# A change to a kernel

A Trainium2 kernel in raw Bass. Each change is traced through the code before it is run; then its result is given, and at the end why.

## The inputs

From the reference program:

~~~python
D_MODEL = 1024
BATCH = 1
SEQ = 512
DEPTH = 2
CHUNK = 64
Q_BLOCK = 128
NORM_EPS = 1e-5
NEG_INF = -1e30
MAX_POS_OFFSET = 4096
MLA_HEADS = 6
MLA_NOPE = 64
MLA_ROPE = 32
MLA_V = 64
MLA_Q_RANK = 256
MLA_KV_RANK = 128
MLA_WIDTH = MLA_HEADS * MLA_V
ROPE_THETA = 10000.0
SSM_GROUPS = 24
SSM_CH = 16
SSM_STATE = 64
SSM_WIDTH = SSM_GROUPS * SSM_CH
STEP_MIN = 1e-3
STEP_MAX = 1e-1
SB_HEADS = 4
SB_DIM = 64
SB_WIDTH = SB_HEADS * SB_DIM
MIX_WIDTH = MLA_WIDTH + SSM_WIDTH + SB_WIDTH
IN_WIDTHS = (MLA_Q_RANK, MLA_KV_RANK, MLA_ROPE, SSM_WIDTH, SB_WIDTH, SB_WIDTH, SB_WIDTH)
IN_WIDTH = MLA_Q_RANK + MLA_KV_RANK + MLA_ROPE + SSM_WIDTH + 3 * SB_WIDTH
MEM_LEN = 256
MEM_HEADS = 4
MEM_HEAD_DIM = D_MODEL // MEM_HEADS
PEER_HEADS = 8
PEER_N_KEYS = 128
PEER_EXPERTS = PEER_N_KEYS * PEER_N_KEYS
PEER_TOPK = 16
PEER_KEY_DIM = 128
PEER_BLOCK = 128
DN_ALPHA = (2 * DEPTH) ** 0.25
DN_BETA = (8 * DEPTH) ** -0.25
kernel_name = 'hybrid_mla_s5_stickbreak_peer_deepnorm'
~~~

The reference program's inputs, by name, type and shape:

~~~text
x: float32 [1, 512, 1024]
mem: float32 [1, 256, 1024]
positions: int32 [1, 512]
w_in: float32 [2, 1024, 1568]
g_cq: float32 [2, 256]
g_ckv: float32 [2, 128]
w_uq: float32 [2, 256, 576]
w_ukv: float32 [2, 128, 768]
ssm_lam_re: float32 [2, 24, 64]
ssm_lam_im: float32 [2, 24, 64]
ssm_log_step: float32 [2, 24]
ssm_b_re: float32 [2, 24, 64, 16]
ssm_b_im: float32 [2, 24, 64, 16]
ssm_c_re: float32 [2, 24, 16, 64]
ssm_c_im: float32 [2, 24, 16, 64]
ssm_d: float32 [2, 24, 16]
w_glu: float32 [2, 384, 384]
b_glu: float32 [2, 384]
g_mix: float32 [2, 1024]
w_out: float32 [2, 1024, 1024]
ln_mix_g: float32 [2, 1024]
ln_mix_b: float32 [2, 1024]
w_mq: float32 [2, 1024, 1024]
w_mkv: float32 [2, 1024, 2048]
w_mo: float32 [2, 1024, 1024]
ln_mem_g: float32 [2, 1024]
ln_mem_b: float32 [2, 1024]
w_pq: float32 [2, 1024, 2048]
peer_sub_keys: float32 [2, 8, 2, 128, 128]
peer_u: float32 [2, 16384, 1024]
peer_v: float32 [2, 16384, 1024]
ln_ffn_g: float32 [2, 1024]
ln_ffn_b: float32 [2, 1024]
~~~

## The kernel

This version passes the check below. Parts that the changes do not touch are left out, as marked.

~~~python
import math
from contextlib import ExitStack
import numpy as np
from concourse import bass, mybir
F32 = mybir.dt.float32
F16 = mybir.dt.float16
I32 = mybir.dt.int32
U32 = mybir.dt.uint32
ACT = mybir.ActivationFunctionType
ALU = mybir.AluOpType
AX = mybir.AxisListType
P = 128
D, SEQ, DEPTH = 1024, 512, 2
KT, NT = D // P, SEQ // P
# ... lines 15 to 18 left out
BH, BD = 4, 64
# ... lines 20 to 66 left out
def split_high(m, act, r, k, slot=None, used=None):
# ... lines 68 to 70 left out
    m.nc.scalar.activation(m.wh[:, slot, :], m.wf[:, k, :], ACT.Copy, scale=WS).then_inc(m.high_done, 1)
# ... lines 72 to 81 left out
def project(m, out, slot, xh, xl, n, order=range(KT), part=slice(0, KT), ready=None):
    wh, wl = (w[:, slot, :].rearrange("p (k c) -> p k c", k=KT) for w in (m.wh, m.wl))
    for i, k in enumerate(order[part]):
# ... lines 85 to 90 left out
def project_rows(m, outs, slot, xh, xl):
    wh, wl = (w[:, slot, :].rearrange("p (k c) -> p k c", k=KT) for w in (m.wh, m.wl))
    for b, out in enumerate(outs):
# ... lines 94 to 127 left out
def ln_act_sd(m, act, n, bank_var):
# ... lines 129 to 131 left out
    m.nc.scalar.activation(m.rs[:, 1, :], m.rs[:, 0, :], ACT.Exp, scale=-0.5).then_inc(n.sd, 1)
# ... lines 133 to 228 left out
def half_act_sd(m, act, n, bank_var, h):
# ... lines 230 to 233 left out
    m.nc.scalar.activation(m.rs[:, 1, half(h)], m.rs[:, 0, half(h)], ACT.Exp, scale=-0.5).then_inc(n.sd, 1)
# ... lines 235 to 317 left out
def setup(nc, m, a):
    x = a.x.rearrange("(k p) t -> p k t", p=P)
    with nc.Block() as block:
# ... lines 321 to 330 left out
        def _(pool):
            nc.gpsimd.memset(m.ones[:, :], 1.0)
            nc.gpsimd.memset(m.full[:, :], -1.0)
            nc.gpsimd.memset(m.rows[:, 0:1], 0.0)
            nc.gpsimd.memset(m.rows[:, 1:2], float(EB * PK))
# ... lines 336 to 344 left out
            for out, src, op, base, step_, cm, fill in (
                    (m.ident, m.ones, ALU.is_equal, 0, -1, 1, 0.0),
                    (m.tri, m.full, ALU.is_ge, 0, -1, 1, 0.0),
# ... lines 348 to 361 left out
        def _(act):
            for f in range(KT):
                act.wait_ge(m.s_x[f * X_PIECES // KT], 16)
                nc.scalar.activation(m.xh[:, f, :], m.xT[:, f, :], ACT.Copy, scale=XS).then_inc(m.yh_done, 1)
# ... lines 366 to 373 left out
    TT, OP = nc.vector.tensor_tensor, ALU
# ... lines 375 to 383 left out
    TT, OP = nc.vector.tensor_tensor, ALU
# ... lines 385 to 404 left out
    TT, OP = nc.vector.tensor_tensor, ALU
# ... lines 406 to 416 left out
    TT, OP = nc.vector.tensor_tensor, ALU
# ... lines 418 to 427 left out
    TT, OP = nc.vector.tensor_tensor, ALU
# ... lines 429 to 448 left out
def sb_cols(a):
    return {0: 0, 1: 512, 3: 896, 2: 1024}[a], SEQ - P * a
# ... lines 451 to 460 left out
SB_W = 1280
SB_STEPS = 5
SB_PARTS = (slice(0, 512), slice(512, SB_W))
SB_IN = ((0,), (1, 3, 2))
def mixer(nc, m, a, layer):
# ... lines 466 to 471 left out
    qsb, ksb, vsb = w.take([2, SEQ]), w.take([2, SEQ]), w.take([NT, BH * BD])
    qh, kh, vm = w.take([MH, SEQ]), w.take([MH, SEQ]), w.take([NT, MH * MV])
# ... lines 474 to 479 left out
    both = w.take([3, SEQ])
# ... lines 481 to 489 left out
    sp_, later, wt = w.take([SB_W]), w.take([SB_W]), w.take([SB_W])
# ... lines 491 to 494 left out
    w.at = share + 3 * SB_W
# ... lines 496 to 512 left out
    nmx, rsum, rinv = small.take([2]), small.take([MH * NT]), small.take([MH * NT])
    half_glu = small.take([3])
    y = [qh[:, 2 * j, :] for j in range(3)] + [u[:, j, :] for j in range(3)] + [qsb[:, j, :] for j in range(2)]
    B = [m.ps[:, b, :] for b in range(8)]
    TT, STT, TS = nc.vector.tensor_tensor, nc.vector.scalar_tensor_tensor, nc.vector.tensor_scalar
    MM = nc.tensor.matmul
    EVAC = N_IN + 10
    def in_bank(n):
        return B[n % 2 if n < BH else 0]
# ... lines 522 to 533 left out
    def head_rows(x, h):
        return x.rearrange("p (b z v) -> p b z v", b=NT, z=2)[:, :, h % 2, :]
# ... lines 536 to 549 left out
    dest = [cq[:, 0, :], cq[:, 1, :], ckv[:, 0, :], kr[:, 0, :], kr[:, 1, :], u[:, 0, :], u[:, 1, :],
            u[:, 2, :], qsb[:, 0, :], qsb[:, 1, :], ksb[:, 0, :], ksb[:, 1, :]]
    iters = [(h, b) for h in range(MH) for b in range(NT)]
    def sync(sp):
# ... lines 554 to 556 left out
        for n in range(RING, T_MQ):
            load_tile(m, sp, a.proj[layer, n], n // RING, n % RING)
            if n == RING + 1:
# ... lines 560 to 564 left out
                for z, dst in enumerate((qh, kh)):
# ... lines 566 to 572 left out
            if n == T_U + 15:
                sp.wait_ge(m.moved_out, 16 * GROUPS)
                sp.wait_ge(m.prepared, 2)
# ... lines 576 to 580 left out
            if n == N_IN + 2 * RING - 1:
                for j in range(GROUPS):
                    sp.wait_ge(m.ssm_y, j + 1)
# ... lines 584 to 589 left out
    def tensor(pe):
        pe.sem_inc(m.tile_used, RING)
        def sb_scores(h):
            rows = slice(64 * (h % 2), 64 * (h % 2) + 64)
            for s in range(NT):
                o, n = sb_cols(s)
                last = MM(m.zb[:, o:o + n], ksb[rows, h // 2, s * P:(s + 1) * P],
                          qsb[rows, h // 2, s * P:], start=True, stop=True)
            return last
        for n in range(N_IN):
# ... lines 600 to 602 left out
            if n == T_VSB:
                sb_scores(0).then_inc(m.sb_z, 1)
            if n < T_VSB:
                last = project(m, B[n % 2], n % RING, m.xh, m.xl, SEQ)
            else:
                last = project_rows(m, [B[n % 2][:, b * P:(b + 1) * P] for b in range(NT)], n % RING,
                                    m.xh, m.xl)
            last.then_inc(m.tile_used, 1)
            if n == T_KRS + 1:
                pe.wait_ge(m.lat_sq, 2)
                for c in range(2):
                    MM(B[2], m.ones[:, :], rt[:, c, :], start=(c == 0), stop=(c == 1))
                pe.wait_ge(m.lat_sq, 3)
                MM(B[3], m.ones[:, :], rt[:, 2, :], start=True, stop=True).then_inc(m.lat_sum, 1)
        pe.wait_ge(m.weights, 16 * N_SMALL)
        pe.wait_ge(m.lat_done, 3)
        def turn_powers(t):
            if t == 0:
                pe.wait_ge(m.prepared, 1)
# ... lines 622 to 627 left out
        for i in range(3):
            pe.wait_ge(m.evac, N_IN + i - 1)
            for c in range(2):
                last = MM(B[(N_IN + i) % 2], uq[:, c, i * P:(i + 1) * P], cq[:, c, :],
# ... lines 632 to 635 left out
        for i in range(3):
            pe.wait_ge(m.evac, N_IN + 3 + i - 1)
            MM(B[(N_IN + 3 + i) % 2], ukv[:, i * P:(i + 1) * P], ckv[:, 0, :], start=True, stop=True)\
                .then_inc(m.up, 1)
            turn_powers(3 + i)
        for b in range(NT):
            pe.wait_ge(m.evac, N_IN + 6 + b - 1)
            MM(B[(N_IN + 6 + b) % 2][:, 0:MH * MV], ckv[:, 0, b * P:(b + 1) * P], ukv[:, MH * NOPE:],
               start=True, stop=True).then_inc(m.up, 1)
        pe.wait_ge(m.prepared, 3)
        pe.wait_ge(m.in_out, 6)
        for st in range(ST):
            j, q = st // 4, st % 4
            out = B[7][32 * q:32 * q + 32, j * P:(j + 1) * P]
            for part, weights in ((slice(0, 32), cz), (slice(32, P), cc)):
                for z in range(2):
                    rhs = weights[:, z, st, :] if part.start == 0 else \
                        weights[:, z, st, 0:STRIDE - 1, :].rearrange("p o c -> p (o c)")
                    last = MM(out[:, part], bs[:, z, st, :], rhs, start=(z == 0), stop=(z == 1))
        last.then_inc(m.in_turned, 1)
        def turned_queries(r):
            if r:
                pe.wait_ge(m.rot_done, r)
            for s in range(2):
                o = MH * NOPE + (2 * s + r) * 96
                for c in range(2):
                    last = MM(B[2 + s][0:96, :], uq[:, c, o:o + 96], cq[:, c, :], start=(c == 0), stop=(c == 1))
# ... lines 663 to 665 left out
        def ssm_in(n):
            if n == 0:
                pe.wait_ge(m.moved_back, 16 * STRIDE * GROUPS)
            if n >= 2:
                pe.wait_ge(m.ssm_mul, n - 1 if n <= BH else n)
            for i in range(2):
                for z in range(2):
                    st = 2 * n + i
                    last = MM(cols(in_bank(n), 2 * z + i), in_weights(z, st), inputs_of(st), start=True, stop=True)
            last.then_inc(m.ssm_bu, 1)
        def ssm_out(n):
            j = n // 2
            if n == 0:
                pe.wait_ge(m.rot_done, 2)
                pe.wait_ge(m.prepared, 4)
                pe.wait_ge(m.evac, EVAC + 1)
            pe.wait_ge(m.ssm_prod, n + 1)
            if n % 2 == 0 and j >= 2:
                pe.wait_ge(m.ssm_y, j - 1)
            for i in range(2):
                st = 2 * n + i
                out = cols(B[2 + j % 2], st % 4)
                MM(out, direct(st), inputs_of(st), start=True, stop=False)
                for z in range(2):
                    state = hh[:, n % 2, z, i * NS:(i + 1) * NS - 1]
                    last = MM(out[:, 1:NS], cc[:, z, st, :, :].rearrange("p o c -> p (o c)"), state,
                              start=False, stop=(z == 1))
            last.then_inc(m.ssm_read, 1)
        def sb_values(h):
            rows = slice(64 * (h % 2), 64 * (h % 2) + 64)
            pe.wait_ge(m.sb_wm, h + 1)
            if h == 2:
                pe.wait_ge(m.sb_y, 1)
            for s in range(NT):
                o, n = sb_cols(s)
                last = MM(B[7][rows, s * P:], vsb[:, s, h * BD:(h + 1) * BD], wt[:, o:o + n],
                          start=(s == 0), stop=(s == NT - 1))
            last.then_inc(m.sb_o, 1)
        ssm_in(0)
# ... lines 705 to 719 stand in the diff
            MM(m.zb[:, o0 + P:o0 + 2 * P], m.full[:, :], sp_[:, o1:o1 + P], start=False, stop=False)
            pe.wait_ge(m.sb_sp, SB_STEPS * h + 5)
            MM(m.zb[:, o1 + 2 * P:o1 + 3 * P], m.full[:, :], later[:, 2 * P:3 * P], start=False, stop=True)
            MM(m.zb[:, o0 + 2 * P:o0 + 4 * P], m.full[:, :], later[:, 0:2 * P], start=False, stop=True)\
                .then_inc(m.sb_t, 1)
            if h == 0:
# ... lines 726 to 732 stand in the diff
                sb_values(h)
            if h == 2:
                ssm_in(BH)
        def mla_s(i):
            h, b = iters[i]
            if i >= 3:
                pe.wait_ge(m.mla_e, i - 2)
            n = P * (b + 1)
            MM(score_bank(i)[:, 0:n], qh[:, h, b * P:n], kh[:, h, 0:n], start=True, stop=True)\
                .then_inc(m.mla_sc, 1)
        def mla_t(i):
            h, b = iters[i]
            n = turning(i)
            pe.wait_ge(m.mla_e, i + 1)
            if n >= 1:
                pe.wait_ge(m.mla_pt, n)
            for c in range(b + 1):
                last = nc.tensor.transpose(B[3][:, c * P:(c + 1) * P],
                                           prob[:, i % 2, c * P:(c + 1) * P], m.ident[:, :])
            last.then_inc(m.mla_tr, 1)
        def mla_o(i):
            h, b = iters[i]
            pe.wait_ge(m.mla_pt, turning(i) + 1)
            if i == 0:
                pe.wait_ge(m.sb_y, 2)
            if h >= 2 and b == 0:
                pe.wait_ge(m.mla_p, h - 1)
            for c in range(b + 1):
                last = MM(head_rows(values_bank(h), h)[:, b, :], probT[:, i % 2, c * P:(c + 1) * P],
                          vm[:, c, h * MV:(h + 1) * MV], start=(c == 0), stop=(c == b))
            last.then_inc(m.mla_av, 1)
        def mla_pair(j):
            n = pair_turning(j)
            pe.wait_ge(m.mla_p, 2 * j + 2)
            pe.wait_ge(m.mla_pt, n)
            for b in range(NT):
                last = nc.tensor.transpose(B[3][:, b * P:(b + 1) * P],
                                           rows_out[:, j % 2, b * P:(b + 1) * P], m.ident[:, :])
# ... lines 771 to 777 stand in the diff
        ssm_out(BH - 1)
        sb_values(BH - 1)
        def glu_product(j, c):
            if (j, c) == (0, 0):
                pe.wait_ge(m.glu_in, 16)
            if j == 0:
                pe.wait_ge(m.gelu_done, (3, 4, 6)[c])
            if (j, c) == (2, 0):
                pe.wait_ge(m.glu_sig, 7)
            last = MM(glu_bank(j), glu[:, c, j * P:(j + 1) * P], u[:, c, :], start=(c == 0), stop=(c == 2))
            if c == 2:
                last.then_inc(m.glu_mm, 1)
        def square_sum(g, f):
            pe.wait_ge(m.grp_sq, SQUARED.index(f) + 1)
            if f == 0:
                pe.wait_ge(m.mla_e, len(iters) - 2)
            tiles = ((0, 1, 2), (6, 7), SSM_TILES)[g]
            MM(B[GROUP_BANK[g]], m.ones[:, :], square_of(f), start=(f == tiles[0]), stop=(f == tiles[-1]))\
                .then_inc(m.grp_sum, 1)
        for i in range(len(iters)):
            if i + 2 < len(iters):
                mla_s(i + 2)
            if i == 1:
                ssm_out(BH)
                pe.wait_ge(m.ssm_y, 2)
            if i == PIECES:
                ssm_out(BH + 1)
# ... lines 805 to 845 left out
        pe.wait_ge(m.mla_e, len(iters))
        pe.wait_ge(m.mla_pt, turning(len(iters) - 1) + 1)
# ... lines 848 to 865 left out
                pe.wait_ge(m.ln_mix.res_added, N_OUT - 1 + t)
            else:
                pe.wait_ge(m.kv_out, t - 1)
            if t < N_MK:
                last = project(m, B[t % 2][:, 0:MEM], n % RING, mh, ml, MEM)
            else:
                last = project_rows(m, [B[t % 2][:, b * P:(b + 1) * P] for b in range(MT)], n % RING, mh, ml)
            last.then_inc(m.tile_used, 1)
        pe.wait_ge(m.mem_low, 1)
        memory_tile(0)
        ln_pe_sums(m, pe, m.ln_mix, B[2])
        memory_tile(1)
        ln_pe_var(m, pe, m.ln_mix, B[3], 0)
        memory_tile(2)
        ln_pe_var(m, pe, m.ln_mix, B[3], 1)
        memory_tile(3)
        ln_pe_var(m, pe, m.ln_mix, B[3], 2)
        ln_pe_var(m, pe, m.ln_mix, B[3], 3)
        for t in range(4, N_MK + N_MV):
            memory_tile(t)
    def scalar(act):
        AF = nc.scalar.activation
        def stick(h):
            act.wait_ge(m.sb_z, h + 1)
            if h >= 1:
# ... lines 891 to 900 stand in the diff
        for n in range(N_IN):
            act.wait_ge(m.tile_used, n + 1 + RING)
            if n < T_VSB:
                bank, out = B[n % 2], dest[n]
                if T_U <= n < T_QSB:
                    bank = bank.rearrange("p (k o) -> p o k", o=STRIDE)
                    out = out.rearrange("p (o k) -> p o k", o=STRIDE)
                AF(out, bank, ACT.Copy, scale=UNSCALE * (SB_SCALE if T_QSB <= n < T_KSB else 1.0))\
                    .then_inc(m.evac, 1)
            else:
                c = (n - T_VSB) * P
                AF(vsb[:, :, c:c + P], B[n % 2].rearrange("p (b c) -> p b c", b=NT), ACT.Copy,
                   scale=UNSCALE).then_inc(m.evac, 1)
            if n < N_IN + N_OUT - RING:
                split_high(m, act, (n + RING) // RING, n % RING)
            if n <= 2:
                act.wait_ge(m.evac, n + 1)
                AF(rt[:, n, :], dest[n], ACT.Square).then_inc(m.lat_sq, 1)
            if n == T_KRS + 2:
                act.wait_ge(m.lat_sum, 1)
                AF(m.rs[:, 0, :], B[2], ACT.Ln, scale=1.0 / QR, bias=m.eps[:, :])
                AF(m.rs[:, 1, :], B[3], ACT.Ln, scale=1.0 / KVR, bias=m.eps[:, :]).then_inc(m.lat_sd, 1)
                act.wait_ge(m.lat_sd, 1)
                AF(m.rs[:, :, :], m.rs[:, :, :], ACT.Exp, scale=-0.5).then_inc(m.lat_sd, 1)
            if n == T_KRS + 4:
                act.wait_ge(m.mem_in, 16)
                AF(mh[:, :, :], memf, ACT.Copy, scale=XS).then_inc(m.mem_high, 1)
            if n == 4:
                act.wait_ge(m.turned, 2)
                AF(m.sinT[:, :], m.sinT[:, :], ACT.Sin)
                AF(m.cosT[:, :], m.cosT[:, :], ACT.Sin).then_inc(m.turned, 1)
                act.preload_act_table_set(LOG_EXP)
            if n == 1:
                act.wait_ge(m.ssm_args, 1)
                AF(v.r, v.lrs, ACT.Exp)
                AF(v.sin, v.a0, ACT.Sin)
                AF(v.cos, v.a1, ACT.Sin).then_inc(m.ssm_trig, 1)
                act.preload_act_table_set(LOG_EXP)
            if n == T_VSB - 1:
                act.wait_ge(m.prepared, 2)
                stick(0)
        for i in range(10):
            act.wait_ge(m.up, i + 1)
            bank = B[(N_IN + i) % 2]
            if i < 6:
                for z in range(2):
                    last = AF((qh, kh)[i // 3][0:NOPE, 2 * (i % 3) + z, :], bank[64 * z:64 * z + 64, :], ACT.Copy,
                              scale=MLA_SCALE if i >= 3 else 1.0)
            else:
                if i == 6:
                    act.wait_ge(m.in_turned, 6)
# ... lines 952 to 957 stand in the diff
            for o in range(STRIDE):
                rows, n = slice(32 * o, 32 * o + 32), P - 32 * o
                AF(direct_a.rearrange("p (j q n) -> p j q n", j=2, q=4)[rows, :, q, 32 * o:], lags[:, 0:2, 0:n], ACT.Copy)
                last = AF(direct_b.rearrange("p (q n) -> p q n", q=4)[rows, q, 32 * o:], lags[:, 2, 0:n], ACT.Copy)
        last.then_inc(m.evac, 1)
# ... lines 963 to 978 stand in the diff
            AF(sig[:, j, :], u[:, j, :], ACT.Square, scale=GELU_CUBE ** 0.5).then_inc(m.glu_sig, 1)
        def glu_tanh(j):
            act.wait_ge(m.gelu_done, (1, 2, 5)[j])
            AF(sig[:, j, :], sig[:, j, :], ACT.Tanh, scale=GELU_SCALE).then_inc(m.glu_sig, 1)
        def glu_gate(j):
            act.wait_ge(m.glu_mm, j + 1)
            AF(sig[:, j, :], glu_bank(j), ACT.Tanh, scale=0.25, bias=half_glu[:, j:j + 1]).then_inc(m.glu_sig, 1)
        def square(f):
            if f == 2:
                act.wait_ge(m.grp_sum, 1)
            AF(square_of(f), y[f], ACT.Square, scale=SSM_PART if f in SSM_TILES else 1.0).then_inc(m.grp_sq, 1)
        def rms(n, k, need, width):
            act.wait_ge(m.grp_sum, need)
            AF(grs[:, k, :], B[GROUP_BANK[k]], ACT.Ln, scale=1.0 / width, bias=m.eps[:, :]).then_inc(m.grp_sd, 1)
            act.wait_ge(m.grp_sd, 2 * n + 1)
            AF(grs[:, k, :], grs[:, k, :], ACT.Exp, scale=-0.5).then_inc(m.grp_sd, 1)
        def high(i):
            f = Y_ORDER[i]
            if i == 0:
                act.wait_ge(m.tile_used, N_IN + RING)
            act.wait_ge(m.y_norm, i + 1)
            AF(*in_time(m.xh[:, f, :], y[f], f in SSM_TILES), ACT.Copy,
               scale=XS * SSM_PART if f in SSM_TILES else XS).then_inc(m.yh_done, 1)
        def mla_copy(i):
            n = P * (iters[i][1] + 1)
            act.wait_ge(m.mla_tr, turning(i) + 1)
            if i >= 2:
                act.wait_ge(m.mla_av, i - 1)
            AF(probT[:, i % 2, 0:n], B[3][:, 0:n], ACT.Copy).then_inc(m.mla_pt, 1)
        def mla_out(j):
            act.wait_ge(m.mla_tr, pair_turning(j) + 1)
            AF(y[j], B[3], ACT.Copy).then_inc(m.mla_pt, 1)
        for i, (h, b) in enumerate(iters):
# ... lines 1012 to 1014 left out
            act.wait_ge(m.mla_nm, i + 1)
            if i >= 2:
                act.wait_ge(m.mla_tr, turning(i - 2) + 1)
            AF(prob[:, i % 2, 0:n], score_bank(i)[:, 0:n], ACT.Exp,
               bias=nmx[:, i % 2:i % 2 + 1], accum_out=rsum[:, i:i + 1]).then_inc(m.mla_e, 1)
            if i == 1:
                act.wait_ge(m.sb_o, BH)
                AF(y[7], B[7], ACT.Copy).then_inc(m.sb_y, 1)
# ... lines 1023 to 1034 left out
            if i == TAN + 4:
                act.wait_ge(m.sb_y, 2)
# ... lines 1037 to 1045 left out
            if i == GATE + 4:
                rms(0, 1, 2, BH * BD)
                act.wait_ge(m.mla_pt, pair_turning(1) + 1)
# ... lines 1049 to 1063 left out
        act.wait_ge(m.mla_pt, pair_turning(2) + 1)
# ... lines 1065 to 1073 left out
        def memory_tile(t):
            n = T_KV + t
            act.wait_ge(m.tile_used, n + 1 + RING)
            if t < N_MK:
                last = AF(km[:, t, :], B[t % 2][:, 0:MEM], ACT.Copy, scale=UNSCALE)
            else:
                c = (t - N_MK) * P
                last = AF(vmem[:, :, c:c + P], B[t % 2][:, 0:MEM].rearrange("p (b c) -> p b c", b=MT), ACT.Copy,
# ... lines 1082 to 1099 left out
    def gpsimd(pool):
# ... lines 1101 to 1142 left out
        box = [P, 2, COARSE, FINE]
        t = tmp[:, 0:UW].rearrange("p (s a b) -> p s a b", s=2, a=COARSE)
        def masks(h):
            pool.wait_ge(m.sb_w, h + 1)
            for s in range(NT):
                o, _n = sb_cols(s)
                last = PT(wt[:, o:o + P], wt[:, o:o + P], m.before[:, :], ALU.mult)
            last.then_inc(m.sb_wm, 1)
        for q in range(UNITS):
            if 2 <= q:
                masks(q - 2)
            c, s = (tab[:, q % 2, z].rearrange("p (s a b) -> p s a b", s=2, a=COARSE) for z in range(2))
            if q >= 2:
                pool.wait_ge(m.ssm_prod, q - 1)
            cf, sf = (fine[:, z, 2 * q:2 * q + 2, 0:FINE].unsqueeze(2).to_broadcast(box) for z in range(2))
            cg, sg = (coarse[:, z, 2 * q:2 * q + 2, :].unsqueeze(3).to_broadcast(box) for z in range(2))
            PT(c, cg, cf, ALU.mult)
            step(PT(t, sg, sf, ALU.mult))
            step(PT(c, c, t, ALU.subtract))
            PT(s, sg, cf, ALU.mult)
            step(PT(t, cg, sf, ALU.mult))
            step(PT(s, s, t, ALU.add))
            pool.sem_inc(m.table, 1)
        ln_pool(m, pool, m.ln_mix, par)
    def vector(dve):
# ... lines 1168 to 1174 stand in the diff
                    o, _n = sb_cols(s)
                    last = TT(sp_[:, o:o + P], sp_[:, o:o + P], m.before[:, :], ALU.mult)
                last.then_inc(m.sb_sp, 1)
            dve.wait_ge(m.sb_sp, SB_STEPS * h + 4)
            (o1, _), (o2, _), (o3, _) = (sb_cols(s) for s in range(1, NT))
            step(TT(later[:, 2 * P:3 * P], sp_[:, o2 + P:o2 + 2 * P], sp_[:, o3:o3 + P], ALU.add))
            TT(later[:, 0:P], sp_[:, o1 + P:o1 + 2 * P], sp_[:, o2:o2 + P], ALU.add)
            TT(later[:, P:2 * P], sp_[:, o1 + 2 * P:o1 + 3 * P], later[:, 2 * P:3 * P], ALU.add).then_inc(m.sb_sp, 1)
        dve.sem_inc(m.split_done, 2 * RING)
        for n in range(N_IN):
            split_low(m, dve, (n + RING) // RING, n % RING)
            if n == 0:
                ssm_angles(m, dve, step, par, v)
            if n == 1:
                dve.wait_ge(m.params, 32)
                step(nc.vector.tensor_copy(ang, turns.bitcast(I32)))
                step(TS(ang, ang, m.freq[:, 0:1], None, ALU.mult))
                reduce_angle(nc, step, m.sinT[:, :], turns, ang, False)
                dve.sem_inc(m.turned, 1)
            if n == 2:
                ssm_factors(m, dve, step, par, v)
            if n == 3:
                reduce_angle(nc, step, m.cosT[:, :], turns, ang, True)
                dve.sem_inc(m.turned, 1)
            if n == 4:
                ssm_out_weights(m, dve, step, v, cz, turned_out)
            if n in (5, 6, 8):
# ... lines 1202 to 1207 left out
                if lag == STRIDE - 1:
                    dve.sem_inc(m.prepared, 1)
# ... lines 1210 to 1216 left out
            if n == T_KRS + 5:
# ... lines 1218 to 1224 left out
                dve.sem_inc(m.prepared, 1)
# ... lines 1226 to 1228 left out
            for o in {T_KRS + 7: (0, 1), T_KRS + 8: (2,), T_KRS + 9: (3,)}.get(n, ()):
                ssm_out_power(m, step, v, [cc[:, z, :, o - 1, :] if o else cz[:, z] for z in range(2)],
                              [cc[:, z, :, o, :] for z in range(2)])
                if o >= 2:
                    dve.sem_inc(m.prepared, 1)
# ... lines 1234 to 1259 left out
        def ssm_turn(n):
            if n:
                dve.wait_ge(m.ssm_prod, n)
            c, s = table_of(n)
            dve.wait_ge(m.table, n + 1)
            dve.wait_ge(m.ssm_bu, n + 1)
            bu = in_bank(n).rearrange("p (z t) -> p z t", z=2)
            TT(pr[:, 0], bu, c, ALU.mult)
            TT(pr[:, 1], bu, s, ALU.mult).then_inc(m.ssm_mul, 1)
        def ssm_mix(n):
            dve.wait_ge(m.ssm_mul, n + 1)
            TT(vv[:, 0, :], pr[:, 0, 0, :], pr[:, 1, 1, :], ALU.add)
            step(TT(vv[:, 1, :], pr[:, 0, 1, :], pr[:, 1, 0, :], ALU.subtract))
# ... lines 1273 to 1277 left out
        def ssm_back(n):
            c, s = table_of(n)
            TT(pr[:, 0], gg, c, ALU.mult)
            step(TT(pr[:, 1], gg, s, ALU.mult))
        def ssm_state(n):
            if n >= 2:
                dve.wait_ge(m.ssm_read, n - 1)
            TT(hh[:, n % 2, 0, :], pr[:, 0, 0, :], pr[:, 1, 1, :], ALU.subtract)
            TT(hh[:, n % 2, 1, :], pr[:, 1, 0, :], pr[:, 0, 1, :], ALU.add).then_inc(m.ssm_prod, 1)
        def ssm_skip(j):
            dve.wait_ge(m.ssm_read, 2 * j + 2)
            for st in range(4 * j, 4 * j + 4):
                x = inputs_of(st)
                last = STT(x, x, par[:, PAR["ssm_d"]][:, st:st + 1], cols(B[2 + j % 2], st % 4), ALU.mult, ALU.add)
            last.then_inc(m.ssm_y, 1)
        def ssm(n):
            ssm_turn(n)
            ssm_mix(n)
            ssm_scan(n, 0)
            step(ssm_scan(n, 1))
            ssm_back(n)
            ssm_state(n)
        def ssm_scans(n):
            ssm_scan(n, 0)
            step(ssm_scan(n, 1))
        def mla_max(i):
            n, k = P * (iters[i][1] + 1), i % 2
            dve.wait_ge(m.mla_sc, i + 1)
            if i >= 2:
                dve.wait_ge(m.mla_e, i - 1)
            nc.vector.reduce_max(nmx[:, k:k + 1], score_bank(i)[:, 0:n], AX.X, negate=True).then_inc(m.mla_nm, 1)
        def head_scale(h):
            dve.wait_ge(m.mla_av, NT * h + NT)
            if h >= 4:
                dve.wait_ge(m.mla_tr, pair_turning(h // 2 - 2) + 1)
            own = slice(NT * h, NT * h + NT)
# ... lines 1314 to 1329 stand in the diff
        ssm_scans(3)
        ssm_skip(0)
# ... lines 1332 to 1337 stand in the diff
        ssm_scans(4)
        mla_max(1)
        ssm_back(4)
        ssm_state(4)
        def gelu_argument(j):
            dve.wait_ge(m.glu_sig, (1, 2, 5)[j])
            STT(sig[:, j, :], sig[:, j, :], 1.0, u[:, j, :], ALU.add, ALU.mult).then_inc(m.gelu_done, 1)
        def gelu_twice(j):
            dve.wait_ge(m.glu_sig, (3, 4, 6)[j])
            STT(u[:, j, :], sig[:, j, :], 1.0, u[:, j, :], ALU.add, ALU.mult).then_inc(m.gelu_done, 1)
        def gated(j):
            dve.wait_ge(m.glu_sig, 7 + j)
            dve.wait_ge(m.glu_mm, 3)
            STT(u[:, j, :], sig[:, j, :], 1.0, u[:, j, :], ALU.add, ALU.mult).then_inc(m.gelu_done, 1)
        TS(half_glu, par[:, PAR["b_glu"]], 0.5, None, ALU.mult)
        def norm(k, need, tiles):
            dve.wait_ge(m.grp_sd, 2 * need)
            for i in tiles:
                f = Y_ORDER[i]
                STT(y[f], y[f], par[:, PAR["g_mix"]][:, f:f + 1], grs[:, k, :], ALU.mult, ALU.mult)\
                    .then_inc(m.y_norm, 1)
        def low(i):
            f = Y_ORDER[i]
            dve.wait_ge(m.yh_done, i + 1)
            low_part, value = in_time(m.xl[:, f, :], y[f], f in SSM_TILES)
            high_part, _ = in_time(m.xh[:, f, :], y[f], f in SSM_TILES)
            STT(low_part, value, XS * SSM_PART if f in SSM_TILES else XS, high_part, ALU.mult, ALU.subtract)\
                .then_inc(m.yl_done, 1)
        for i in range(len(iters)):
# ... lines 1367 to 1370 left out
            if i >= 6 and i % NT == 2:
                head_scale((i - 6) // NT)
            if i == 0:
                ssm_turn(BH + 1)
            if i == 1:
                ssm_mix(BH + 1)
            if i == 2:
                ssm_scan(BH + 1, 0)
            if i == 3:
                step(ssm_scan(BH + 1, 1))
            if i == 4:
                ssm_back(BH + 1)
            if i == 5:
                ssm_state(BH + 1)
# ... lines 1385 to 1445 left out
def memory(nc, m, a, layer):
# ... lines 1447 to 1452 left out
    MM = nc.tensor.matmul
    iters = [(h, b) for h in range(XH) for b in range(NT)]
# ... lines 1455 to 1463 left out
    def tensor(pe):
# ... lines 1465 to 1473 left out
        def scores(i):
# ... lines 1475 to 1478 left out
            for c in range(PAIR):
                last = MM(B[2 + i % 2][:, 0:MEM], q[:, PAIR * h + c, b * P:(b + 1) * P],
# ... lines 1481 to 1490 left out
        def values(h):
            pe.wait_ge(m.mem_pt, NT * (h + 1))
            for f in range(PAIR):
# ... lines 1494 to 1496 left out
                for c in range(MT):
                    last = MM(B[6 + f], vm[:, c, n * P:(n + 1) * P], probT[:, h % 2, c, :],
# ... lines 1499 to 1533 left out
        for j, f in enumerate(MO_LATE):
# ... lines 1535 to 1545 left out
    def scalar(act):
        AF = nc.scalar.activation
        def query(f):
            n = T_MQ + f
            act.wait_ge(m.tile_used, n + 1 + RING)
            AF(q[:, f, :], B[f % 2], ACT.Copy, scale=UNSCALE).then_inc(m.q_out, 1)
            split_high(m, act, (n + RING) // RING, n % RING)
        def exps(i):
# ... lines 1554 to 1556 left out
            AF(prob[:, i % 2, :], B[2 + i % 2][:, 0:MEM], ACT.Exp, scale=MEM_SCALE,
               bias=nmx[:, i % 2:i % 2 + 1], accum_out=rsum[:, i % 2:i % 2 + 1]).then_inc(m.mem_e, 1)
        def copy(i):
# ... lines 1560 to 1563 left out
            AF(probT[:, h % 2, :, b * P:(b + 1) * P],
               B[4 + i % 2][:, 0:MEM].rearrange("p (c t) -> p c t", c=MT), ACT.Copy)\
                .then_inc(m.mem_pt, 1)
        def high(h):
            for f in range(PAIR):
                n = PAIR * h + f
                act.wait_ge(m.mem_av, n + 1)
                AF(m.xh[:, n, :], B[6 + f], ACT.Copy, scale=XS).then_inc(m.mem_yh, 1)
# ... lines 1572 to 1647 left out
        def residual(f, t, bank, count, last=False):
# ... lines 1649 to 1705 left out
ST_N = NT - 1
# ... lines 1707 to 1753 left out
def experts(nc, m, a, layer):
    w = Region(m.work, m.words)
    scores = w.take([NT, PH * 2, PK])
# ... lines 1757 to 1774 left out
    v = Region(scores.rearrange("p a h n -> p (a h n)"), NT * PH * 2 * PK)
# ... lines 1776 to 1803 left out
    TT, STT, TS = nc.vector.tensor_tensor, nc.vector.scalar_tensor_tensor, nc.vector.tensor_scalar
    MM = nc.tensor.matmul
# ... lines 1806 to 1811 left out
    def sync(sp):
# ... lines 1813 to 1821 left out
        def keep(j):
            sp.wait_ge(m.tile_out, N_PQ + j + 1 + 2)
            sp.dma_start(m.hid[j], gst[j % RING]).then_inc(m.g_out[j % RING], 16)
            for tt in range(1, NT):
                c = j + SOONER - spread_slots(tt).stop
                if c in range(STORES if tt < NT - 1 else HEAD):
                    sp.wait_ge(m.staged, tt * CPT + 2)
                    store_gates(tt, c, m.gates_out if tt < NT - 1 else m.gates_head)
        for j in range(EB):
            if j >= LATER:
                keep(j - LATER)
# ... lines 1833 to 1842 left out
        for g in range(LAST_KEPT + 1):
# ... lines 1844 to 1852 left out
            for k in range(RING):
                if EB + g * RING + k - LATER < EB:
                    keep(EB + g * RING + k - LATER)
                block(g, k)
            if g % KEPT_PACE == 0:
                c = HEAD + g // KEPT_PACE
                store_gates(NT - 1, c, m.gates_kept[(c - HEAD) // KEPT])
# ... lines 1860 to 1868 left out
    def tensor(pe):
        pe.sem_inc(m.scored, 2)
        pe.sem_inc(m.spread, 2)
        def score(r, k):
# ... lines 1873 to 1875 left out
            for b in range(NT):
                last = MM(B[2 + k % 2][:, b * P:(b + 1) * P], qb[:, k % 2, b * P:(b + 1) * P],
# ... lines 1878 to 1919 left out
        for f in range(KT):
            last = nc.tensor.transpose(B[4 + f // NT][:, (f % NT) * P:(f % NT + 1) * P], m.xT[:, f, 0:P],
# ... lines 1922 to 1927 left out
        with pe.Fori(0, ST_N) as tt:
# ... lines 1929 to 1934 left out
            for z, x in enumerate((first, second, gate)):
# ... lines 1936 to 1939 left out
            with pe.Fori(0, R_CHUNK) as i:
                for k in range(RING):
                    projected_others(tt * R_TOK + i + (R_PQ + R_PICK + R_SEL + 2), k)
                    for c in range(k * CPH, (k + 1) * CPH):
# ... lines 1944 to 1946 left out
                        for t in range(TC):
                            out = B[4 + 2 * (c % 2) + t // 4][:, (t % 4) * P:(t % 4 + 1) * P]
                            MM(out, bhi[c % 2][:, :, t], ahot[c % 2][:, t // TI, :, t % TI], start=True, stop=False)
                            last = MM(out, blo[c % 2][:, :, t], ahot[c % 2][:, t // TI, :, t % TI], start=False,
# ... lines 1951 to 1955 left out
        def add_block(g, k, first=False, last=False):
            wait_tile(m, pe, g + (R_0 + R_PQ + R_U), k)
            pe.wait_ge(m.prod_done, g * RING + (k + 1))
            for f in ([2, 3, 4, 5, 6, 7, 0, 1] if first else range(KT)):
# ... lines 1960 to 1964 left out
                MM(out, m.wh[:, k, c], ph[:, k, :], start=first, stop=False)
                MM(out, m.wh[:, k, c], pl[:, k, :], start=False, stop=False)
                done = MM(out, m.wl[:, k, c], ph[:, k, :], start=False, stop=last)
# ... lines 1968 to 1981 left out
        for f in range(KT - 4):
            pe.wait_ge(m.ln_ffn.res_added, f + 1)
            MM(B[0], m.ones[:, :], m.xT[:, f, :], start=(f == 0), stop=False)
        for z, f in enumerate(FFN_PAIRS):
            pe.wait_ge(m.ln_ffn.res_added, f + 2 + z)
            last = MM(B[0], m.ones[:, :], m.rs[:, z, :], start=False, stop=(z == 1))
        last.then_inc(m.ln_ffn.sum, 1)
        ln_pe_vars(m, pe, m.ln_ffn, B[1])
    def scalar(act):
# ... lines 1991 to 1998 left out
        def keep_scores(i):
            act.wait_ge(m.scored, i + (1 + 2))
            AF(scores[:, :, i, :], B[2 + i % 2].rearrange("p (b n) -> p b n", b=NT), ACT.Copy)\
                .then_inc(m.sc_copied, 1)
        for i in range(N_PQ):
# ... lines 2004 to 2006 left out
            AF(qb[:, k % 2, :], B[4 + k if r == 0 else k % 2], ACT.Copy, scale=UNSCALE).then_inc(m.tile_out, 1)
# ... lines 2008 to 2012 left out
        AF(xtok, m.ps[:, 4:6, :].rearrange("p b t -> p (b t)"), ACT.Copy).then_inc(m.xtok_in, 1)
# ... lines 2014 to 2019 left out
        def product_high(g, k):
            act.wait_ge(m.multiplied, g * RING + (k + 1))
            AF(ph[:, k, :], gw[:, k, 0, :], ACT.Copy, scale=XS).then_inc(m.prod_high, 1)
# ... lines 2023 to 2025 left out
        for j in range(EB):
            for tt in range(NT):
                if j == pick_slot(tt) + 2:
                    act.wait_ge(m.best, tt + 1)
                    AF(gate, gate, ACT.Exp).then_inc(m.gate_e, 1)
                if tt and j == pick_slot(tt) + RING + TURN:
                    act.wait_ge(m.sel_turned, tt)
                    AF(firstT, B[2][:, 0:P], ACT.Copy).then_inc(m.sel_high, 1)
                    AF(secondT, B[2][:, P:2 * P], ACT.Copy).then_inc(m.sel_high, 1)
                    AF(ghi, B[2][:, 2 * P:3 * P], ACT.Copy, scale=GS).then_inc(m.sel_high, 1)
# ... lines 2036 to 2041 left out
            for tt in range(1, NT):
                slots = spread_slots(tt)
                if j in slots:
                    if tt > 1 and j == slots.start:
                        act.wait_ge(m.gates_out, 16 * STORES * (tt - 1))
                    for c in range(CPH):
                        n = (j - slots.start) * CPH + c
                        act.wait_ge(m.spread, (tt - 1) * CPT + n + 1 + 2)
                        AF(stage[:, :, n * TC:(n + 1) * TC],
                           m.ps[:, 4 + 2 * (n % 2):6 + 2 * (n % 2), :].rearrange("p z (t i) -> p i (z t)", i=P),
                           ACT.Copy, scale=1 / GS).then_inc(m.staged, 1)
# ... lines 2053 to 2062 left out
    def gpsimd(pool):
# ... lines 2064 to 2074 left out
        rows = a.experts.rearrange("l e p d -> (l e p) d")
        for i in range(N_SEL):
            if i >= GR:
                pool.wait_ge(m.added, i - GR + 2)
            pool.indirect_dma_start(vrow[:, i % GR, :], None, rows,
# ... lines 2080 to 2082 left out
    def vector(dve):
# ... lines 2084 to 2101 left out
        def sums(out, first_n, a0, b_n):
            rows = out.rearrange("p (a b) -> p a b", b=b_n)
            return TT(rows, first_n[0][:, a0:a0 + rows.shape[1]].unsqueeze(2).to_broadcast(list(rows.shape)),
                      first_n[1][:, 0:b_n].unsqueeze(1).to_broadcast(list(rows.shape)), ALU.add)
        def lists_of(tt):
            return lists.get(tt, (tv, ti, bv, bp))
        def choose_lists(which):
            jobs = []
            for z, (tt, hc) in enumerate(which):
# ... lines 2111 to 2113 left out
        def choose_sums(which):
            jobs = []
            for z, (tt, h) in enumerate(which):
# ... lines 2117 to 2224 left out
        TS(uidx, flat_id, m.rows[:, 0:1], None, ALU.add)
        TS(vidx, flat_id, m.rows[:, 1:2], None, ALU.add).then_inc(m.idx_ready, 1)
        for tt in range(1, NT):
# ... lines 2228 to 2239 left out
            for n, j in enumerate(spread_slots(tt), 2):
# ... lines 2241 to 2277 left out
                add_row(g * RING + k, g, k)
        split_low(m, dve, R_0 + R_PQ + 2 * R_U, 0)
        product_low(R_U - 1, RING - 1)
        for k in range(RING):
            add_row((R_U - 1) * RING + k, R_U - 1, k)
        for k in range(1, RING - 1):
            split_low(m, dve, R_0 + R_PQ + 2 * R_U, k)
        TS(m.rows[:, 0:1], m.rows[:, 0:1], float(EB * PK), None, ALU.add)
        TS(m.rows[:, 1:2], m.rows[:, 1:2], float(2 * EB * PK), None, ALU.add)
        dve.wait_ge(m.x_back, 16)
        for f in range(KT):
            if f < KT - 1:
                dve.wait_ge(m.out_done, f + 1)
            else:
                dve.wait_ge(m.tile_used, (R_0 + R_PQ + 2 * R_U) * RING + RING)
            STT(m.xT[:, f, :], B[f], UNSCALE / ALPHA, m.xT[:, f, :], ALU.mult, ALU.add).then_inc(m.ln_ffn.res_added, 1)
            if f in FFN_PAIRS:
                z = FFN_PAIRS.index(f)
                dve.wait_ge(m.ln_ffn.res_added, f + 1 + z)
                TT(m.rs[:, z, :], m.xT[:, f - 1, :], m.xT[:, f, :], ALU.add).then_inc(m.ln_ffn.res_added, 1)
        ln_params(m, dve, m.ln_ffn, par)
        split_low(m, dve, R_0 + R_PQ + 2 * R_U, RING - 1)
        step.restart()
        ln_dve(m, dve, m.ln_ffn, B[0])
    return sync, tensor, scalar, gpsimd, vector
# ... lines 2303 to 2309 stand in the diff
sc_copied best gate_e selected sel_turned sel_high hot spread
staged gates_out gates_head gw_used multiplied prod_high prod_done out_done xtok_turned xtok_in idx_ready dots dots_gelu added
x_saved x_back second_hot moved_out moved_back in_turned in_out""".split()
X_PIECES = 4
SETUP_SEMAPHORES = "s_x0 s_x1 s_x2 s_x3 s_small s_pool".split()
LATE_SEMAPHORES = "turned mo_half zeroed gates_kept0 gates_kept1 gates_kept2".split()
NORM_SEMAPHORES = "res_added sum centred sq var sd params out even even_out odd_out low".split()
def program(nc, inputs, out, depth=DEPTH):
    with ExitStack() as ctx:
        def sb(name, shape, dt=F32):
            return ctx.enter_context(nc.sbuf_tensor(name, shape, dt))
        a = Named()
        (a.x, a.mem, a.positions, a.freq, a.mask, a.par, a.proj, a.experts, a.urows, a.keys, a.uq, a.ukv, a.glu,
         a.cz, a.bs) = (inputs[n] for n in INPUTS)
        a.tiles = a.proj
        a.proj = a.tiles[0:DEPTH * N_PROJ].rearrange("(l n) p c -> l n p c", l=DEPTH)
        m = Named()
        m.nc = nc
        m.row_in = [ctx.enter_context(nc.semaphore(f"row_in{k}")) for k in range(GR)]
# ... lines 2329 to 2335 stand in the diff
         m.mem_e, m.mem_p, m.mem_tr, m.mem_pt, m.mem_av, m.mem_yh, m.mem_yl, m.keys_in, m.tile_out, m.act_step,
         m.dve_step, m.pool_step, m.scored, m.sc_copied, m.best, m.gate_e,
         m.selected, m.sel_turned, m.sel_high, m.hot, m.spread, m.staged, m.gates_out, m.gates_head,
         m.gw_used, m.multiplied, m.prod_high, m.prod_done, m.out_done, m.xtok_turned, m.xtok_in, m.idx_ready,
         m.dots, m.dots_gelu, m.added, m.x_saved, m.x_back, m.second_hot, m.moved_out, m.moved_back, m.in_turned,
         m.in_out) = sems
        m.loaded = [ctx.enter_context(nc.semaphore(f"loaded{k}")) for k in range(RING)]
        m.g_out = [ctx.enter_context(nc.semaphore(f"g_out{k}")) for k in range(RING)]
        m.gw_in = [ctx.enter_context(nc.semaphore(f"gw_in{k}")) for k in range(RING)]
        norms = []
        for name in ("mix", "mem", "ffn"):
            n = Named()
            own = [ctx.enter_context(nc.semaphore(f"ln_{name}_{x}")) for x in NORM_SEMAPHORES]
            (n.res_added, n.sum, n.centred, n.sq, n.var, n.sd, n.params, n.out, n.even, n.even_out, n.odd_out,
             n.low) = own
            n.g, n.b = PAR[f"ln_{name}_g"], PAR[f"ln_{name}_b"]
            norms.append((n, own))
        m.ln_mix, m.ln_mem, m.ln_ffn = (n for n, _ in norms)
        nums = [s.num for s in [*sems, *m.loaded, *m.g_out, *m.gw_in, *(s for _, own in norms for s in own)]]
        m.xT = sb("xT", [P, KT, SEQ])
        m.xh, m.xl = sb("xh", [P, KT, SEQ], F16), sb("xl", [P, KT, SEQ], F16)
        m.wf = sb("wf", [P, RING, D])
        m.wh, m.wl = sb("wh", [P, RING, D], F16), sb("wl", [P, RING, D], F16)
        m.sq = sb("sq", [P, 2, LN_W, SEQ])[:, :, :, :]
        m.sqf = m.sq.rearrange("p a b t -> p (a b) t")
        m.gain, m.bias = sb("gain", [P, KT]), sb("bias", [P, KT])
        m.rs = sb("rs", [P, 2, SEQ])
        m.ident, m.ones, m.full, m.tri, m.before = (
            sb(n, [P, P]) for n in ("ident", "ones", "full", "tri", "before"))
# ... lines 2365 to 2372 left out
        m.ps = ctx.enter_context(nc.psum_tensor("ps", [P, 8, SEQ], F32))
        m.zb = m.ps[:, 4:7, :].rearrange("p b t -> p (b t)")
# ... lines 2375 to 2379 left out
        m.rows = sb("rows", [P, 2])
# ... lines 2381 to 2429 left out
def layouts(i):
# ... lines 2431 to 2438 left out
    for b in range(NT):
# ... lines 2440 to 2471 left out
    for z, (b, c) in enumerate(((i["ssm_b_re"], i["ssm_c_re"]), (i["ssm_b_im"], i["ssm_c_im"]))):
# ... lines 2473 to 2490 left out
~~~

## The check

Each version is built for the chip and then run in the instruction-level simulator with its race detector on. The run must end, and the outputs must be finite and agree with the reference within bounds. A version can fail by a data race, a semaphore race, a deadlock, NaN or inf, wrong values, a read of memory that it has not written, or a refusal by the build. The simulator fills memory that was never written with NaN and refuses most reads of bytes that still belong to an earlier tile.

## Change 1, to the kernel above

~~~diff
--- before.py
+++ after.py
@@ -705,15 +705,11 @@
         for h in range(BH):
             rows = slice(64 * (h % 2), 64 * (h % 2) + 64)
             for i, part in enumerate(SB_IN):
-                pe.wait_ge(m.sb_sp, SB_STEPS * h + 2 * i + 1)
+                pe.wait_ge(m.sb_sp, SB_STEPS * h + 2 * i + 2)
+                pe.wait_ge(m.act_step, 8 * h + 7 + i)
                 for s in part:
                     o, n = sb_cols(s)
-                    MM(m.zb[:, o:o + n], ksb[rows, h // 2, s * P:(s + 1) * P], qsb[rows, h // 2, s * P:],
-                       start=(s < NT - 1), stop=False)
-                pe.wait_ge(m.sb_sp, SB_STEPS * h + 2 * i + 2)
-                for s in part:
-                    o, n = sb_cols(s)
-                    MM(m.zb[:, o:o + n], m.tri[:, :], sp_[:, o:o + n], start=False, stop=False)
+                    MM(m.zb[:, o:o + n], m.tri[:, :], sp_[:, o:o + n], start=(s < NT - 1), stop=(s == 3))
             (o0, _), (o1, _), (o2, _), (o3, _) = (sb_cols(s) for s in range(NT))
             MM(m.zb[:, o2 + P:o2 + 2 * P], m.full[:, :], sp_[:, o3:o3 + P], start=False, stop=True)
             MM(m.zb[:, o1 + P:o1 + 2 * P], m.full[:, :], sp_[:, o2:o2 + P], start=False, stop=False)
@@ -726,7 +722,7 @@
                 turned_queries(1)
             if h + 1 < BH:
                 ssm_in(h + 1)
-                pe.wait_ge(m.sb_w, h + 1)
+                pe.wait_ge(m.sb_sum, h + 1)
                 sb_scores(h + 1).then_inc(m.sb_z, 1)
                 if h:
                     ssm_out(h - 1)
@@ -771,7 +767,7 @@
             last.then_inc(m.mla_tr, 1)
         ssm_out(BH - 2)
         pe.wait_ge(m.rot_done, 2)
-        pe.wait_ge(m.sb_w, BH)
+        pe.wait_ge(m.sb_sum, BH)
         mla_s(0)
         mla_s(1)
         ssm_in(BH + 1)
@@ -891,10 +887,15 @@
                 act.wait_ge(m.sb_t, h)
             for i, c in enumerate(SB_PARTS):
                 AF(sp_[:, c], m.zb[:, c], ACT.Abs).then_inc(m.act_step, 1)
-                act.wait_ge(m.act_step, 6 * h + 3 * i + 1)
+                act.wait_ge(m.act_step, 8 * h + 3 * i + 1)
                 AF(sp_[:, c], sp_[:, c], ACT.Exp, scale=-1.0).then_inc(m.act_step, 1)
-                act.wait_ge(m.act_step, 6 * h + 3 * i + 2)
+                act.wait_ge(m.act_step, 8 * h + 3 * i + 2)
                 AF(sp_[:, c], sp_[:, c], ACT.Ln, bias=1.0).then_inc(m.act_step, 1)
+        def keep(h):
+            if h:
+                act.wait_ge(m.sb_o, h)
+            for c in SB_PARTS:
+                AF(wt[:, c], m.zb[:, c], ACT.Copy).then_inc(m.act_step, 1)
         act.wait_ge(m.params, 32)
         AF(v.step, par[:, PAR["log_step"]], ACT.Exp).then_inc(m.ssm_exp, 1)
         act.sem_inc(m.high_done, RING)
@@ -952,6 +953,8 @@
                 last = AF(vm[:, i - 6, :], bank[:, 0:MH * MV], ACT.Copy)
             last.then_inc(m.evac, 1)
         act.wait_ge(m.in_turned, 7)
+        act.wait_ge(m.prepared, 4)
+        keep(0)
         act.wait_ge(m.zeroed, 1)
         for q in range(4):
             lags = B[7][32 * q:32 * q + 32, 0:GROUPS * P].rearrange("p (j n) -> p j n", j=GROUPS)
@@ -963,16 +966,15 @@
         for h in range(BH):
             if h:
                 stick(h)
+                keep(h)
             if h == 1:
                 act.wait_ge(m.rot_done, 2)
                 act.dma_start(glu, a.glu[layer].rearrange("p (a c) -> p a c", a=3)).then_inc(m.glu_in, 16)
             if h == 2:
                 act.wait_ge(m.sb_o, h)
                 AF(y[6], B[7], ACT.Copy).then_inc(m.sb_y, 1)
-            act.wait_ge(m.sb_t, h + 1)
-            if h >= 1:
-                act.wait_ge(m.sb_o, h)
-            AF(wt[:, :], m.zb[:, 0:SB_W], ACT.Exp).then_inc(m.sb_w, 1)
+            act.wait_ge(m.sb_sum, h + 1)
+            AF(wt[:, :], wt[:, :], ACT.Exp).then_inc(m.sb_w, 1)
         def glu_square(j):
             act.wait_ge(m.ssm_y, GROUPS)
             act.wait_ge(m.moved_back, 16 * STRIDE * (GROUPS + j + 1))
@@ -1168,7 +1170,7 @@
         step = Steps(dve, m.dve_step)
         def stick_sums(h):
             for i, c in enumerate(SB_PARTS):
-                dve.wait_ge(m.act_step, 6 * h + 3 * i + 3)
+                dve.wait_ge(m.act_step, 8 * h + 3 * i + 3)
                 STT(sp_[:, c], m.zb[:, c], 0.0, sp_[:, c], ALU.max, ALU.add).then_inc(m.sb_sp, 1)
                 dve.wait_ge(m.sb_sp, SB_STEPS * h + 2 * i + 1)
                 for s in SB_IN[i]:
@@ -1314,16 +1316,27 @@
             step(nc.vector.reciprocal(rinv[:, own], rsum[:, own]))
             TT(head_rows(rows_out[:, h // 2 % 2, :], h), head_rows(values_bank(h), h),
                rinv[:, own].unsqueeze(2).to_broadcast([P, NT, MV]), ALU.mult).then_inc(m.mla_p, 1)
+        def sum_up(h):
+            dve.wait_ge(m.sb_t, h + 1)
+            dve.wait_ge(m.act_step, 8 * h + 8)
+            TT(wt[:, :], m.zb[:, 0:SB_W], wt[:, :], ALU.add).then_inc(m.sb_sum, 1)
         turn_queries(0)
+        sum_up(0)
         ssm(0)
         turn_queries(1)
         stick_sums(1)
-        ssm(1)
+        ssm_turn(1)
+        ssm_mix(1)
+        sum_up(1)
+        ssm_scans(1)
+        ssm_back(1)
+        ssm_state(1)
         ssm_turn(2)
         ssm_mix(2)
         stick_sums(2)
         ssm_scans(2)
         ssm_back(2)
+        sum_up(2)
         ssm_state(2)
         ssm_turn(3)
         ssm_mix(3)
@@ -1332,6 +1345,7 @@
         stick_sums(3)
         ssm_back(3)
         ssm_state(3)
+        sum_up(3)
         ssm_turn(4)
         ssm_mix(4)
         mla_max(0)
@@ -2303,7 +2317,7 @@
 INPUTS = "x mem positions freq mask par proj experts urows keys uq ukv glu cz bs".split()
 SEMAPHORES = """prepared split_done tile_used high_done params weights evac lat_sq lat_sum
 lat_done up rot rot_done ssm_exp ssm_args ssm_trig table ssm_bu ssm_mul ssm_prod ssm_read
-ssm_y sb_z sb_sp sb_t sb_w sb_wm sb_o sb_y mla_sc mla_nm mla_e mla_p mla_tr mla_pt mla_av
+ssm_y sb_z sb_sp sb_t sb_sum sb_w sb_wm sb_o sb_y mla_sc mla_nm mla_e mla_p mla_tr mla_pt mla_av
 gelu_done glu_in glu_mm glu_sig grp_sq grp_sum y_norm yh_done yl_done
 lat_sd grp_sd mem_in mem_high mem_low kv_out q_out mem_sc mem_nm mem_e mem_p mem_tr mem_pt mem_av
 mem_yh mem_yl keys_in tile_out act_step dve_step pool_step scored
@@ -2329,7 +2343,7 @@
         sems = [ctx.enter_context(nc.semaphore(name)) for name in SEMAPHORES]
         (m.prepared, m.split_done, m.tile_used, m.high_done, m.params, m.weights, m.evac, m.lat_sq, m.lat_sum, m.lat_done, m.up, m.rot, m.rot_done,
          m.ssm_exp, m.ssm_args, m.ssm_trig, m.table, m.ssm_bu, m.ssm_mul, m.ssm_prod, m.ssm_read,
-         m.ssm_y, m.sb_z, m.sb_sp, m.sb_t, m.sb_w, m.sb_wm, m.sb_o, m.sb_y, m.mla_sc, m.mla_nm, m.mla_e,
+         m.ssm_y, m.sb_z, m.sb_sp, m.sb_t, m.sb_sum, m.sb_w, m.sb_wm, m.sb_o, m.sb_y, m.mla_sc, m.mla_nm, m.mla_e,
          m.mla_p, m.mla_tr, m.mla_pt, m.mla_av, m.gelu_done, m.glu_in, m.glu_mm, m.glu_sig,
          m.grp_sq, m.grp_sum, m.y_norm, m.yh_done, m.yl_done,
          m.lat_sd, m.grp_sd, m.mem_in, m.mem_high, m.mem_low, m.kv_out, m.q_out, m.mem_sc, m.mem_nm,
~~~

### Trace

1. The hunks in order.
- PE head loop: the second score matmuls into `m.zb` (banks 4 to 6) go. The `m.tri` matmuls take `start=(s < NT - 1)`, `stop=(s == 3)`, and wait on `sb_sp` and `act_step`.
- PE: the wait before `sb_scores(h + 1)` moves from `sb_w` to `sb_sum`.
- PE: the wait before `mla_s(0)` moves from `sb_w` to `sb_sum`.
- ACT `stick`: `act_step` stride 6 becomes 8. New `keep(h)` copies `m.zb` to `wt`.
- ACT: `prepared >= 4`, then `keep(0)`.
- ACT loop: `keep(h)` after `stick(h)`. Exp runs in place on `wt` after `sb_sum`.
- DVE `stick_sums`: stride 8.
- DVE: `sum_up(h)` adds `m.zb` into `wt`, for h = 0..3.
- The last hunks declare and unpack `sb_sum`.

2. Counts of `act_step`. Head h: `stick` gives 8h+1..8h+6, `keep` gives 8h+7 and 8h+8. Head 0: DVE waits for 3 and 6, PE for 7 and 8, `sum_up` for 8. Head 3: 27 and 30, 31 and 32, 32. Only ACT increments it in the printed lines, in program order stick(0), keep(0), stick(1). Any later users of `act_step` would be in left-out lines. `sb_sum` follows `sb_t` in both the name list and the tuple, so the unpacking matches.

3. Accumulation flags. `sb_cols` gives s=0: columns 0:512 (bank 4), s=1: 512:896, s=3: 896:1024 (both bank 5), s=2: 1024:1280 (bank 6). The order is 0, then 1, 3, 2. s=1 starts and clears bank 5's bits; s=3 has `start=False`, finds its bits clear and overwrites the score, as the Trainium skill, "PSUM — Partial Sum Buffer", states for a matmul without the first flag. The `m.full` matmuls then add where the tri matmuls set bits. The new `stop=(s == 3)` sits on 896:1024. The printed `m.full` outputs cover 128:256, 256:512, 640:768, 768:896 and 1152:1280; one further line is left out. The sum is the old one without the score, which `sum_up` adds back: exp(sum + z) as before.

4. Do the tri matmuls overwrite scores still being read? Part 0 waits for `sb_sp >= 5h+2`, past the STT read of bank 4, and `act_step >= 8h+7`, the copy of bank 4. Part 1 waits for 5h+4 and 8h+8. Both readers finish first, so PE's writes are ordered.

5. Does `sb_scores(h + 1)` overwrite `m.zb` too early? The last reader is now `sum_up(h)`, and `pe.wait_ge(m.sb_sum, h + 1)` sits on that TT's completion. `mla_s(0)` is held likewise by `sb_sum >= 4`. The Exp no longer touches PSUM.

6. The chain on `wt`. `keep(h)` writes after `sb_o >= h`; `sb_values(h-1)` waited for `sb_wm`, which followed `sb_w`, so the old Exp, masks and matmul reads are done. `sum_up` waits for `act_step >= 8h+8` and `sb_t >= h+1`. Exp waits for `sb_sum`. The two parts cover 0:1280, so nothing unwritten is read. The TT has one PSUM input and one SBUF input, which is legal. The region `wt` shares before `keep(0)` is defined in left-out lines; `prepared >= 4` stands before the copy.

7. New neighbours in PSUM: `keep(h)` on ACT reads `m.zb[:, c]`, and `STT(sp_[:, c], m.zb[:, c], ...)` in `stick_sums(h)` on DVE reads the same columns. Does anything order the two? Head 1 by hand:
- Ln of part 0 completes, `act_step` = 11. DVE may read bank 4 from then on.
- Ln of part 1 completes, `act_step` = 14. DVE may read banks 5 and 6 from then on.
- ACT's next instructions are `act.wait_ge(m.sb_o, 1)` and the copies of bank 4 (15) and of banks 5 and 6 (16).
`keep` waits on no `sb_sp` count, and `stick_sums` waits only for 11 and 14, never for 15 or 16. `sb_o >= 1` comes from `sb_values(0)`, issued in PE's trip h = 0, whose waits (`sb_wm >= 1`, `sb_sum >= 1`) precede `stick_sums(1)` on DVE. So it carries no order from those STTs. DVE reaches `stick_sums(1)` after `ssm(0)` and `turn_queries(1)`, at a time independent of the copies. Heads 2 and 3 have the same shape, at counts 19/22 against 23/24 and 27/30 against 31/32.

8. Is that pair harmful, being two reads? The same PSUM page states that two engines on one bank and quadrant at once raise a collision error, a ScalarE read against a VectorE read included, and that colliding readers mostly get wrong data. Both accesses span all 128 partitions of banks 4 to 6. In the old code each ACT read of these banks was ordered: Abs precedes the STT of its own part through `act_step`, Abs of part 1 (banks 5, 6) overlapped only the STT on bank 4, and the Exp waited for `sb_t`. The copies are the first unordered ACT reads: a PSUM bank conflict. For head 0 the call of `stick_sums(0)` is left out, and `prepared >= 4` or `in_turned >= 7` may order it, so the finding rests on heads 1 to 3.

9. Is a hang met earlier? Head 0: PE's part 0 needs `keep(0)`, which needs `in_turned >= 7` and `prepared >= 4`. PE increments `in_turned` before the loop; the other increments are left out. `sum_up(0)` now precedes `ssm(0)` and needs `sb_t >= 1`, which PE gives after `ssm_in(0)` without any `ssm` result. `turn_queries(0)` precedes it and feeds `turned_queries(1)`.

10. Later trips. PE trip 0: `ssm_in(1)`, `sb_sum >= 1`, `sb_scores(1)`, `sb_values(0)`, which needs `masks(0)` at q = 2 after Exp(0); that Exp follows `sb_sum >= 1`. `keep(1)` gets `sb_o` = 1. Trip 1: `sb_t` = 2 needs `stick_sums(1)`, placed before `sum_up(1)`; `ssm_turn(1)` needs `table >= 2` and `ssm_bu >= 2`, both earlier. `ssm_in(2)` needs `ssm_mul >= 1`. `sb_values(1)` needs `masks(1)` at q = 3, after q = 2 with `ssm_prod >= 1`. Trip 2: `stick_sums(2)` precedes `sum_up(2)`; `ssm_out(1)` needs `ssm_prod >= 2`; `masks(2)` follows q = 3, needing `ssm_prod >= 2`. `ssm_state(2)` needs `ssm_read >= 1` from trip 1. Trip 3: `ssm_skip(0)` needs `ssm_read >= 2` from trip 2; `ssm_state(3)` the same; then `sum_up(3)` after `sb_t` = 4. No cycle appears in the printed lines.

11. Removed waits. ACT's `sb_t >= h+1` is implied by `sb_sum`; its `sb_o >= h` moved into `keep`. PE's removed `sb_sp` waits are covered by the higher ones. No tile was added, so space is unchanged.

12. Weighing. The arithmetic, counts and write orders close, and no deadlock shows. A fault remains, that of steps 7 and 8: the copies in `keep(h)` and the STTs in `stick_sums(h)` read banks 4 to 6 from two engines with no semaphore between them, first at head 1 at the latest. The missing order holds on every schedule. The forecast is a data race in the form of a PSUM bank conflict.

Verdict before the run: it fails with a data race (chance of passing: 24 in 100).

### Result

The version failed with a data race.

~~~text
PsumBankConflict: PSUM bank conflict (core 0): Activation READ(ps) and the earlier DVE READ(ps) both use PSUM bank 4, partitions 0-31, and nothing orders them: the earlier instruction is DVE instruction #143 and engine Activation is only synchronized with DVE instructions through #142.
Prior Instruction I-10385 : DVE TensorScalarPtr wait:S[act_step]>=3 out=[dt.float32@work_set+21760:[[28160, 128], [1, 512]]] in=[dt.float32@ps_set+2048:[[4096, 128], [1, 512]], 0, dt.float32@work_set+21760:[[28160, 128], [1, 512]]] op0=AluOpType.max reverse0=False op1=AluOpType.add reverse1=False apply_transpose=False is_tensor_scalar_addr=False is_scalar_tensor_tensor=True is_tensor_tensor_scan=False negate_second_output=False  update:S[sb_sp]++1
Current Instruction I-7058 : ACT Activation wait:S[prepared]>=4 out=[dt.float32@work_set+24320:[[28160, 128], [1, 512]]] in=[dt.float32@ps_set+2048:[[4096, 128], [1, 512]], 0, 1, 0] func=ActivationFunctionType.Copy  update:S[act_step]++1
~~~

## Why change 1 failed

Another version passed the same check. Against the failing version:

~~~diff
--- before.py
+++ after.py
@@ -709,7 +709,7 @@
                 pe.wait_ge(m.act_step, 8 * h + 7 + i)
                 for s in part:
                     o, n = sb_cols(s)
-                    MM(m.zb[:, o:o + n], m.tri[:, :], sp_[:, o:o + n], start=(s < NT - 1), stop=(s == 3))
+                    MM(m.zb[:, o:o + n], m.tri[:, :], sp_[:, o:o + n], start=(s < NT - 1), stop=False)
             (o0, _), (o1, _), (o2, _), (o3, _) = (sb_cols(s) for s in range(NT))
             MM(m.zb[:, o2 + P:o2 + 2 * P], m.full[:, :], sp_[:, o3:o3 + P], start=False, stop=True)
             MM(m.zb[:, o1 + P:o1 + 2 * P], m.full[:, :], sp_[:, o2:o2 + P], start=False, stop=False)
@@ -894,7 +894,8 @@
         def keep(h):
             if h:
                 act.wait_ge(m.sb_o, h)
-            for c in SB_PARTS:
+            for i, c in enumerate(SB_PARTS):
+                act.wait_ge(m.sb_sp, SB_STEPS * h + 2 * i + 1)
                 AF(wt[:, c], m.zb[:, c], ACT.Copy).then_inc(m.act_step, 1)
         act.wait_ge(m.params, 32)
         AF(v.step, par[:, PAR["log_step"]], ACT.Exp).then_inc(m.ssm_exp, 1)
~~~

The added `keep(h)` copies `m.zb[:, c]` on ScalarE, while `STT(sp_[:, c], m.zb[:, c], 0.0, sp_[:, c], ALU.max, ALU.add)` in `stick_sums(h)` reads the same columns on VectorE. `keep` waits on no `sb_sp` count, and the STT waits only for the Ln. The message names head 0, part 0: I-10385 (`act_step>=3`, updates `sb_sp`) and I-7058 (Copy after `prepared>=4`), 512 columns at element 2048, which is bank 4 (4 × 512). ScalarE is synchronized with DVE through #142 and the STT is #143, so `prepared >= 4` does not reach it.

The rule comes from the Trainium skill, "PSUM — Partial Sum Buffer", and the message agrees: two engines may not use one bank and quadrant at once, read against read included. In the original kernel Abs preceded the STT through `act_step`, and the Exp waited for `sb_t`, which follows `sb_sp >= 5h+5`.

The repair adds `act.wait_ge(m.sb_sp, SB_STEPS * h + 2 * i + 1)`: counts 5h+1 and 5h+3 are the completion increments of the two STTs, so each copy follows the STT on its own banks. This cures the fault by a real order. The other line that differs, `stop=False` in place of `stop=(s == 3)`, is a matmul flag and orders nothing between ScalarE and VectorE. On a chip an overlap would, by that page, raise a collision error and mostly corrupt the reads (not run).

The trace in hindsight. Steps 7 and 8 decided it: they paired the copies in `keep` with the STTs in `stick_sums` on banks 4 to 6 and applied the read-against-read rule. A false clause, without effect on the forecast: step 3 says that one further line among the `m.full` matmuls is left out, but the diff's lines 705 to 719 and the printed lines from 720 on show all five of them. Step 8 left head 0 open because the call of `stick_sums(0)` is left out; the result settles it: the conflict is met at head 0, bank 4, and neither `prepared >= 4` nor `in_turned >= 7` orders it. The pairs traced for heads 1 to 3 were not reached (not run). Steps 2, 6 and 9 rested partly on left-out lines; the passing version keeps those counts and waits and shows no hang in the simulator.

To carry over. When a change adds a ScalarE or VectorE read of a PSUM bank, list every other engine's access to that bank, reads included, and find the semaphore count that orders each pair for every trip, the first one too.
